# A change to a kernel

A Trainium2 kernel in raw Bass. Each change is traced through the code before it is run; then its result is given, and at the end why.

## The inputs

From the reference program:

~~~python
D_MODEL = 1024
BATCH = 1
SEQ = 1024
DEPTH = 1
N_META = 16
GRID_W = 64
BRANCH_W = D_MODEL // 2
D_MIX = 3 * BRANCH_W
NORM_EPS = 1e-6
NA_HD = 64
NA_HEADS = BRANCH_W // NA_HD
WIN_R = 8
WIN_C = 16
GLA_HEADS = 4
GLA_DV = BRANCH_W // GLA_HEADS
GLA_DK = GLA_DV // 2
GLA_KW = GLA_HEADS * GLA_DK
GLA_LR = 16
GLA_NORMALIZER = 16.0
GLA_CHUNK = 64
GLA_NORM_EPS = 1e-5
RW_N = 64
RW_HEADS = BRANCH_W // RW_N
RW_W_LORA = 64
RW_A_LORA = 64
RW_V_LORA = 32
RW_GN_EPS = 64e-5
CONV_W = 3
NA_COLS = 4 * BRANCH_W
GLA_COLS = 2 * GLA_KW + 2 * BRANCH_W + 2 * GLA_LR
RW_SHIFT_COLS = 3 * BRANCH_W + 2 * RW_W_LORA + 2 * RW_A_LORA
RW_COLS = RW_SHIFT_COLS + BRANCH_W
P_IN = NA_COLS + GLA_COLS + RW_COLS
_first_inputs = first_inputs
_narrow_inputs = first_inputs
DEPTH_2 = 2
N_MIXERS = 2
HEAD_DIM = 64
N_Q_HEADS = D_MODEL // HEAD_DIM
N_KV_HEADS = N_Q_HEADS // 4
GQA_GROUP = N_Q_HEADS // N_KV_HEADS
WINDOW = 128
BLOCK = 128
ROT_DIM = HEAD_DIM // 4
ROPE_THETA = 500000.0
def setup_inputs(seed=0):
    out = dict(first_inputs(seed))
    for name, value in second_inputs(seed + 1).items():
        if name != "x":
            out[name + "_2"] = value
    return out
def setup_inputs(seed=0):
    import zlib
    import numpy as np
    out = dict(_drawn_inputs(seed))
    spreads = {}
    factors = {'attn_sink_2': 64.0, 'lru_b_rgate_2': 55.421, 'lru_b_igate_2': 33.595}
    for name, (base, spread) in spreads.items():
        noise = np.random.default_rng([zlib.crc32(name.encode()), seed]).standard_normal(out[name].shape)
        drawn = base * np.exp(spread * noise) if base else spread * noise
        out[name] = __import__('jax').numpy.asarray(drawn.astype(out[name].dtype))
    for name, factor in factors.items():
        out[name] = (out[name] * factor).astype(out[name].dtype)
    return out
~~~

## The kernel

This version passes the check below. Parts that the changes do not touch are left out, as marked.

~~~python
from contextlib import ExitStack, contextmanager
import numpy as np
import concourse.bass as bass
from concourse import mybir
F32 = mybir.dt.float32
I32 = mybir.dt.int32
U32 = mybir.dt.uint32
ALU = mybir.AluOpType
ACT = mybir.ActivationFunctionType
AX = mybir.AxisListType
P = 128
D = 1024
KD = D // P
SEQ = 1024
META = 16
# ... lines 16 to 19 left out
NT = SEQ // P
# ... lines 21 to 28 left out
QUARTER = P // 4
# ... lines 30 to 37 left out
NE, FF, CAP = 16, 1024, 128
# ... lines 39 to 43 left out
        self.sem, self.n = sem, 0
    def up(self, by=1):
        self.n += by
        return self.sem, by
    def now(self):
        return self.sem, self.n
class Core:
    def __init__(self, nc, ctx):
        self.nc, self.phases = nc, 0
        self.constants_done = Tally(ctx.enter_context(nc.semaphore("constants_done")))
        self.first_in = [Tally(ctx.enter_context(nc.semaphore(f"first_in{i}"))) for i in range(2)]
# ... lines 55 to 58 left out
        self.swaps = [[Tally(ctx.enter_context(nc.semaphore(f"{name}{layer}"))) for name in ("gathered", "scattered")]
# ... lines 60 to 65 left out
    def sb(self, name, shape, dt=F32):
        return self.own(name, shape, dt)
    def sem(self, name):
        t = Tally(self.ctx.enter_context(self.nc.semaphore(f"{name}_{self.number}")))
        self.tallies.append(t)
        return t
# ... lines 72 to 82 left out
def beside(ap, step, at=1):
    dims = [list(d) for d in ap.ap]
    dims.insert(at, [step, 2])
    return bass.AP(tensor=ap.tensor, offset=ap.offset, ap=dims)
# ... lines 87 to 89 left out
        st = Stage(k, sb, ctx)
        yield st
        st.restart()
def constants(k, sb):
    gp, done = k.nc.gpsimd, k.constants_done
    c = {name: sb(name, [P, P], F32) for name in ("ident", "ones", "before", "after", "upto", "from")}
    c.update((name, sb(name, [P, CH], F32)) for name in ("upto64", "from64"))
# ... lines 97 to 103 left out
        gp.affine_select(out=ap, in_=ap, compare_op=ALU.is_ge, fill=0.0, base=base, pattern=[[col, cols]],
                         channel_multiplier=part).then_inc(*done.up())
# ... lines 106 to 115 left out
    def later():
# ... lines 117 to 128 left out
        for q in range(4):
            at = slice(QUARTER * q, QUARTER * q + NE)
            gp.wait_ge(*done.now())
            gp.tensor_tensor(fold[:, :], fold[:, :], c["ident"][:, at], ALU.add).then_inc(*done.up())
# ... lines 133 to 139 left out
def block_one_norm(k, c, ps, io, hnT, sb):
    nc = k.nc
    with stage(k, sb) as st:
# ... lines 143 to 148 left out
        g_in, zeroed, eps_set = st.sem("norm_g_in"), st.sem("hnT_zeroed"), st.sem("eps_set")
# ... lines 150 to 168 left out
        def gpsimd(gp):
            gp.memset(hnT[:, :, 0:M0], 0.0).then_inc(*zeroed.up())
# ... lines 171 to 205 left out
        def tensor(pe):
            pe.wait_ge(*k.ident_done)
            for i in range(n):
# ... lines 209 to 212 left out
                for b in range(KD):
                    t = pe.transpose(bank(i, b // 4)[:, (b % 4) * P:(b % 4) * P + r],
                                     xt[i][0:r, b * P:(b + 1) * P], c["ident"][0:r, 0:r])
# ... lines 216 to 223 left out
def project(pe, ps, w, src, spans, banks, out_rows=P):
# ... lines 225 to 239 left out
def attention_branch(k, c, ps, io, hnT, mix, sb):
    nc = k.nc
    with stage(k, sb) as st:
# ... lines 243 to 255 left out
        ahead, low = [t.now() for t in k.first_in], st.sem("gla_low_cleared")
# ... lines 257 to 288 left out
        at = {}
# ... lines 290 to 346 left out
        def images_gpsimd(gp):
            gp.wait_ge(mask_in.sem, 1)
            gp.wait_ge(biased.sem, 1)
            for p, rb in ((p, rb) for p in range(NP) for rb in range(4)):
                if p:
                    gp.wait_ge(maxed.sem, STEPS * (p - 1) + 2 * rb + 2)
                for f in range(2):
                    if rb in (1, 2):
                        gp.wait_ge(*imaged.now())
                        gp.tensor_tensor(middle[:, :, :], bias[:, f, p, 0:BIAS_ROWS - 1, :],
                                         mask[:, 3, 0:BIAS_ROWS - 1].unsqueeze(2).broadcast_to([P, BIAS_ROWS - 1, BIAS_COLS]),
                                         ALU.add).then_inc(*imaged.up())
                        gp.wait_ge(*imaged.now())
                    for x in range(3):
                        for line, row, count in ROWS[rb]:
                            rows = middle[:, row:row + count, :] if rb in (1, 2) else bias[:, f, p, row:row + count, :]
                            gp.tensor_tensor(image[f][rb][:, x, line:line + count, :], rows[:, :, BASE_AT[x]:BASE_AT[x] + WIDE],
                                             mask[:, x, :].unsqueeze(1).broadcast_to([P, count, WIDE]),
# ... lines 365 to 368 left out
        def load_bias(sp):
            rpb = bass.AP(io["rpb_padded"].tensor, RPB_PAD - BASE_AT[0],
# ... lines 371 to 412 left out
        def project_tensor(pe, kind, p, lo, hi):
            b, s = at[kind, p]
            if b < 2:
                pe.wait_ge(*ahead[b])
# ... lines 417 to 427 left out
        def turn_tensor(pe, p, i):
# ... lines 429 to 433 left out
            for j in range(4 * i, 4 * i + 4):
                x = pe.transpose(turn_bank(p, i)[:, (j % 4) * P:(j % 4 + 1) * P], vT[:, j // 5, 4 * (j % 5):4 * (j % 5) + 4, :].rearrange("p a b -> p (a b)"),
                                 c["ident"][:, :])
# ... lines 437 to 465 left out
        def turn_probs_tensor(pe, i):
            p, rb, w = item(i)
            pe.wait_ge(spread.sem, i + 1)
            for j in range(3):
                keys = P if j < 2 else tail(rb)
                x = pe.transpose(bank(i)[0:keys, j * P:(j + 1) * P], s_sb[i % 6][:, j * P:j * P + keys], c["ident"][:, :])
# ... lines 472 to 490 left out
        def turn_masks_tensor(pe):
            pe.wait_ge(*mask_built.now())
            for x in range(4):
                y = pe.transpose(ps[0][:, x * P:(x + 1) * P], maskT[:, x, :], c["ident"][:, :])
# ... lines 495 to 521 left out
        def span_scalar(ac, kind, p, j):
# ... lines 523 to 532 left out
            elif kind == K:
                out = kT[p % 2]
                ac.wait_ge(*cleared.now())
                if j == 0:
                    for line in META_LINES:
                        ac.activation(out[:, line * CH + META:line * CH + 3 * META].rearrange("p (i c) -> p i c", c=META),
                                      bank_of(s)[:, 0:META].unsqueeze(1).broadcast_to([P, 2, META]), ACT.Copy)
# ... lines 540 to 543 left out
            else:
                ac.wait_ge(*cleared.now())
                for x, first in enumerate(WINDOW):
                    if j == 0:
                        m = META_AT[KIND[x]]
                        ac.activation(vT[:, x, META_LINES[0]:NC + 2:NC - 3, m:m + META],
                                      bank_of(s)[:, 0:META].unsqueeze(1).broadcast_to([P, 2, META]), ACT.Copy)
                        pieces = [(META, 0, 4), (META + 4 * CH, 5, 1)]
                    else:
                        pieces = [(0, col // CH, w // CH)]
                    for start, line, count in pieces:
# ... lines 555 to 679 left out
    for d, at in ((0, 0), (1, CH - 1)):
# ... lines 681 to 696 left out
def gla_branch(k, c, ps, io, hnT, mix, sb):
    nc = k.nc
    with stage(k, sb) as st:
# ... lines 700 to 702 left out
        wv, w_low, ahead = st.sb("w_values", [P, KD, 2 * P]), low_rank(k), k.first_in[0].now()
        gd, up = st.sb("gla_gd", [48, COLS]), st.sb("gla_up", [48, 2 * P])
# ... lines 705 to 711 left out
        S = [st.sb(f"gla_state{d}", [P, NC + 2, P]) for d in range(2)]
# ... lines 713 to 814 left out
        def gd_tensor(pe):
            pe.wait_ge(*ahead)
# ... lines 817 to 850 left out
        def scores_tensor(pe, p, j):
# ... lines 852 to 865 left out
            for i, ch in enumerate(chunks_of(j)):
                for d in range(2):
                    for h in range(2):
                        if j:
                            x = pe.matmul(b[HALF[h], d, i, :], ke[d][HALF[h], tokens(ch)], qe[d][HALF[h], tokens(ch)])
                        y = pe.matmul(t[HALF[1 - h], d, i, :], ke[d][HALF[h], tokens(ch)], c["ident"][HALF[h], HALF[h]])
# ... lines 872 to 1091 left out
        def mask_vector(ve, p, j):
            ve.wait_ge(scored.sem, 4 * p + j)
            ve.tensor_tensor(A[:, :, RB * (j - 1):RB * j, :], ps[3][:, :].rearrange("p (d c t) -> p d c t", d=2, t=CH),
                             mask[:, :, :].unsqueeze(2).broadcast_to([P, 2, RB, CH]), ALU.mult).then_inc(*masked.up())
        def decay_vector(ve, p, j):
            n, first = len(chunks_of(j)), chunks_of(j)[0]
            for d in range(2):
# ... lines 1099 to 1101 left out
                ve.tensor_tensor(S[d][:, at:at + n, :], ps[5 + d][:, 0:n * P].rearrange("p (c v) -> p c v", v=P),
                                 dec[p][d][:, first:first + n].unsqueeze(2).broadcast_to([P, n, P]),
# ... lines 1104 to 1193 left out
def rwkv_branch(k, c, ps, io, hnT, mix, sb):
    nc = k.nc
    with stage(k, sb) as st:
        PAIRS, GROUPS, FULL = 4, 5, 4
        wb, ahead = k.first + [st.sb("w_block2", [P, KD, P])], [t.now() for t in k.first_in]
# ... lines 1199 to 1212 left out
        S, eps = st.sb("rw_state", [P, 2, CH]), st.sb("rw_eps", [P, 1])
# ... lines 1214 to 1300 left out
        def setup_gpsimd(gp):
# ... lines 1302 to 1321 left out
            for d in range(2):
                gp.tensor_tensor(ar_eye[d][:, :, sr], ar_eye[d][:, :, sr],
                                 eye[:, :].unsqueeze(1).broadcast_to([P, FULL, CH]), ALU.add).then_inc(*g.up())
# ... lines 1325 to 1347 left out
        def group_gpsimd(gp, G):
            L = Lane(G)
            gp.wait_ge(masked.sem, 4 * G + 4)
            for d in range(2):
                gp.tensor_tensor(L.TT[B_(d)], L.SC[B_(d), d, :, :, sa],
                                 eye[B_(d), :].unsqueeze(1).unsqueeze(1).broadcast_to([CH, 2, L.n, CH]),
# ... lines 1354 to 1400 left out
        def block_tensor(pe, i, banks, spans, parts=None, done=1):
            if i < 2:
                pe.wait_ge(*ahead[i])
# ... lines 1404 to 1509 left out
        def a_tensor(pe, G):
            L = Lane(G)
            pe.wait_ge(inv_masked.sem, G + 1)
            for i in range(L.n):
                for d in range(2):
                    x = pe.matmul(L.tall(2)[B_(d), :, i, :], AR[d][:, L.first[d] + i, sa], c["ident"][:, :])
            x.then_inc(*a_turned.up())
        def kb_tensor(pe, G):
            L = Lane(G)
            pe.wait_ge(masked.sem, 4 * G + 4)
            for d in range(2):
                for i in range(L.n):
                    for h in range(2):
                        x = pe.transpose(L.flat(h)[:, d, i, :], KB[d][HALF[h], L.first[d] + i, :], c["ident"][HALF[h], HALF[h]])
            x.then_inc(*kb_turned.up())
        def v_turn_tensor(pe, G):
            L = Lane(G)
            pe.wait_ge(a_copied.sem, G + 1)
            for i in range(L.n):
                for d in range(2):
                    at = CH * (L.first[d] + i)
                    x = pe.matmul(L.tall(2)[K_(d), :, i, :], v[:, at:at + CH], c["ident"][:, :])
# ... lines 1532 to 2032 left out
        def masks_vector(ve, G, d):
# ... lines 2034 to 2036 left out
            for h in range(2):
                ve.tensor_tensor(L.SC[:, d, h], L.bank[h][:, 0:L.n * P].rearrange("p (c t) -> p c t", t=P),
                                 mask[:, :].unsqueeze(1).broadcast_to([P, L.n, P]), ALU.mult).then_inc(*masked.up())
        def powers_vector(ve, G):
            L = Lane(G)
            ve.wait_ge(p0_made.sem, G + 1)
            ve.tensor_tensor(L.part(0).rearrange("p (u t) -> p u t", t=CH),
                             L.bank[2][:, 0:2 * L.n * CH].rearrange("p (u t) -> p u t", t=CH),
                             m_inv[1 if L.q else 0][:, :].unsqueeze(1).broadcast_to([P, 2 * L.n, CH]),
# ... lines 2046 to 2068 left out
        def qpd_vector(ve, G):
# ... lines 2070 to 2077 left out
            for d in range(2):
                ve.tensor_tensor(L.ds[:, d], L.flat(1)[:, d],
                                 dec[L.p % 2][d][:, L.cols(d)].unsqueeze(2).broadcast_to([P, L.n, CH]),
# ... lines 2081 to 2281 left out
def load_out_project(sp, src, blocks, w, wt, xt, src_in, w_in, taken, beside=lambda t: None):
# ... lines 2283 to 2308 left out
def block_one_out(k, ps, io, mix, X, sb):
    nc = k.nc
    with stage(k, sb) as st:
# ... lines 2312 to 2430 left out
        def sum_inputs(en, p):
            a11, a12, a21, a22 = (block(p, r, down) for r in range(2) for down in range(2))
            if p < 2:
                for b in range(BLOCKS):
                    en.wait_ge(mix_in[b].sem, 16)
            else:
                en.wait_ge(*((third_in.sem, 32) if p == 2 else (fourth_in.sem, 16)))
                if p == 2:
                    en.wait_ge(third_early.sem, 16)
            if p:
                en.wait_ge(made.sem, made_at(p - 1, "s1t1"))
            en.tensor_tensor(x_sum[:, 0], a21, a22, ALU.add).then_inc(*x_summed.up())
            en.wait_ge(x_summed.sem, x_summed_at(p, "s1"))
            if p:
                en.wait_ge(made.sem, made_at(p - 1, "s2t2"))
            en.tensor_tensor(x_sum[:, 1], x_sum[:, 0], a11, ALU.subtract).then_inc(*x_summed.up())
            en.wait_ge(x_summed.sem, x_summed_at(p, "s2"))
            en.tensor_tensor(x_sum[:, 3], a12, x_sum[:, 1], ALU.subtract).then_inc(*x_summed.up())
            if p:
                en.wait_ge(made.sem, made_at(p - 1, "s3t3"))
            en.tensor_tensor(x_sum[:, 2], a11, a21, ALU.subtract).then_inc(*x_summed.up())
# ... lines 2452 to 2571 left out
def transpose_x(nc, c, ps, X, xT, st, x_in=None):
    turned, even, odd = st.sem("x_turned"), st.sem("x_even_copied"), st.sem("x_odd_copied")
# ... lines 2574 to 2576 left out
    def tensor(pe):
        for i in range(2 * NT):
# ... lines 2579 to 2583 left out
            for b in range(4):
                m = pe.transpose(ps[i % 8][:, b * P:b * P + P], X[:, t, (4 * h + b) * P:(4 * h + b + 1) * P],
                                 c["ident"][:, :])
# ... lines 2587 to 2601 left out
def windowed_attention(k, c, ps, io, X, mix, sb):
    nc = k.nc
    with stage(k, sb) as st:
# ... lines 2605 to 2715 left out
        def tokens_of(s):
            return slice(512 * (ORDER[s] % 2), 512 * (ORDER[s] % 2) + 512)
# ... lines 2718 to 2721 left out
        def product_tensor(pe, s, lo, hi):
# ... lines 2723 to 2731 left out
            for d in range(lo, hi):
                w = wq[1][:, d, t % 2, :]
                x = pe.matmul(main_bank(s)[:, :], w, xT[:, d, tokens_of(s)], start=d == 0, stop=d == KD - 1)
# ... lines 2735 to 2816 left out
        def cos_vector(ve, s):
            ve.wait_ge(raw_copied.sem, s + 1)
            ve.tensor_tensor(part(ORDER[s]), raw[:, side(s)], cos[:, tokens_of(s)], ALU.mult).then_inc(*cosined.up())
        def sin_vector(ve, s):
            ve.wait_ge(turned.sem, s + 1)
            ve.tensor_tensor(tmp[:, side(s)], turn_bank(s)[:, :], sin[:, tokens_of(s)], ALU.mult).then_inc(*sined.up())
# ... lines 2823 to 2852 left out
        def join(ve, out, a, b, op=ALU.add):
            ve.tensor_tensor(out, a, b, op).then_inc(*joined.up())
        def join_raw(ve, s, a, b, op=ALU.add):
# ... lines 2856 to 2897 left out
        def tensor(pe):
            pe.wait_ge(rotated.sem, LATE)
            for i in range(STEPS):
# ... lines 2901 to 2911 left out
                if 2 <= i < n + 2:
                    u, qb, pair = items[i - 2]
                    for h in range(2):
                        pe.wait_ge(spread.sem, 2 * (i - 2) + h + 1)
                        for z in range(len(blocks_of(qb))):
                            x = pe.transpose(ps[2 * u + h][:, z * P:(z + 1) * P], s_sb[u][:, h, z * P:(z + 1) * P],
                                             c["ident"][:, :])
# ... lines 2919 to 3047 left out
        def gpsimd(gp):
            def set_sink(i):
                u, qb, pair = items[i]
                head = 8 * (pair // 4) + pair % 4
                gp.tensor_copy(s_sb[u][:, :, width(qb):width(qb) + 1],
                               sink[:, head:head + 5:4].unsqueeze(2)).then_inc(*sunk.up())
# ... lines 3054 to 3074 left out
def lru(k, c, ps, io, X, mix, sb):
    nc = k.nc
    with stage(k, sb) as st:
# ... lines 3078 to 3101 left out
        small_in, zeroed, series, grown = st.sem("l_small_in"), st.sem("l_zeroed"), st.sem("l_series"), st.sem("l_series_exp")
# ... lines 3103 to 3106 left out
        convolved, gated_in, gates = (st.sem(n) for n in ("convolved", "gates_in", "gates"))
# ... lines 3108 to 3129 left out
        def freed(use):
            n, i = divmod(use - 8, USES)
            if i >= 14:
                return gates.sem, GATED * n + i - 13
# ... lines 3134 to 3163 left out
        def setup_gpsimd(gp):
            gp.memset(raw[:, :, :], 0.0).then_inc(*zeroed.up())
            gp.wait_ge(*zeroed.now())
            gp.memset(eps[:, :], LN_EPS).then_inc(*zeroed.up())
        def setup_scalar(ac):
            ac.wait_ge(series.sem, 1)
            ac.activation(sm[0][:, :, :], sm[0][:, :, :], ACT.Exp).then_inc(*grown.up())
            ac.wait_ge(zeroed.sem, 2)
# ... lines 3172 to 3196 left out
        def sync(sp):
# ... lines 3198 to 3221 left out
            for t in range(NT):
                sp.dma_start(X[:, t, :], k.x_rows[t * P:(t + 1) * P, :]).then_inc(*x_again[t].up(16))
# ... lines 3224 to 3230 left out
        def tensor(pe):
# ... lines 3232 to 3279 left out
            pe.wait_ge(gates.sem, GATED * (N - 1) + 12)
# ... lines 3281 to 3315 left out
        def scalar(ac):
# ... lines 3317 to 3331 left out
            def gate_sigmoids(n, u):
# ... lines 3333 to 3336 left out
                for q, dst in enumerate((rr, ii)):
                    for j, (col, w) in enumerate(HALVES):
                        s = 2 * (2 * u + q) + j
                        ac.wait_ge(gated_in.sem, GATED * n + s + 1)
                        ac.activation(dst[u][:, col:col + w], bank(gate_use(n, s))[:, :], ACT.Sigmoid,
                                      bias=bg[:, q, z, 2 * n + x:2 * n + x + 1]).then_inc(*gates.up())
            def decay(n, u):
                x, z = lanes[u]
                rate = lam[:, z, 2 * n + x:2 * n + x + 1]
                ac.wait_ge(gates.sem, GATED * n + 4 * (u + 1))
# ... lines 3347 to 3396 left out
        def vector(ve):
# ... lines 3398 to 3455 left out
            def scale_in(n, u):
                ve.wait_ge(gates.sem, GATED * n + 4 * (u + 1))
# ... lines 3458 to 3658 left out
def moe(k, c, ps, io, layer, X, rows, out, sb):
    nc, core = k.nc, k
    with stage(k, sb) as st:
        x_rows, y_rows = rows
        k.x_rows = x_rows
        ring, second = st.sb("ring", [P, SLABS, 2, HALF_FF]), st.sb("m_second_ring", [P, 4, 2, HALF_FF])
        spare = k.first + [st.sb("m_spare2", [P, KD, P])]
        xg, xs, hs = st.sb("m_picked", [P, D]), st.sb("m_picked_T", [P, D]), st.sb("m_hidden_T", [P, FF])
        hid, ys, wr = st.sb("m_hidden", [P, FF]), st.sb("m_ys", [P, D]), k.router[layer]
        raw = [st.sb(f"m_logits{i}", [P, P]) for i in range(3)]
# ... lines 3669 to 3674 stand in the diff
        row0 = st.sb("m_row", [P, SEQ])
        rank, junk, chosen = st.sb("m_rank", [P, FAST, NT]), [st.sb(f"m_junk{i}", [P, 512]) for i in range(4)], st.sb("m_chosen", [P, NT, P])
# ... lines 3677 to 3692 stand in the diff
        mean, squared, varied, rooted, scaled, stored, out_done = (st.sem(n) for n in (
            "mean", "squared", "varied", "rooted", "scaled", "stored", "out_done"))
        last_added, last_chain, last_squared, last_rooted, last_done = (st.sem(n) for n in (
            "last_added", "last_chain", "last_squared", "last_rooted", "last_done"))
        dst, lst = x_rows if out is None else out[0], st.sb("m_last_stats", [P, 6])
# ... lines 3698 to 3700 left out
        SEVEN = range(FAST, NE - 1)
# ... lines 3702 to 3724 left out
        tokens_of = lambda e: spare[2][:, :, :].rearrange("p k t -> p (k t)") if e in SEVEN and e % 2 == 0 else xs[:, :]
        x_blocks = lambda e: tokens_of(e).rearrange("p (k t) -> p k t", t=P)
        x_sum = lambda i: chosen[:, 2 * i:2 * i + 2, :].rearrange("p a (b t) -> p (a b) t", t=CH)
        half_bank = lambda e, h: 2 * (1 - h if e == NE - 1 else h)
        first_bank = lambda e: ps[2 if e % 2 == 0 else 0]
# ... lines 3730 to 3735 stand in the diff
        t2 = lambda j: X[:, j, :]
# ... lines 3737 to 3745 left out
        def slab(e, i):
# ... lines 3747 to 3751 left out
            if i < 16:
                h, d = i // 8, i % 8
                w = io["moe_w_gate_up_2"][layer][e][d * P:(d + 1) * P, :]
# ... lines 3755 to 3760 stand in the diff
            def load_quarter(e, q):
# ... lines 3762 to 3770 left out
            for e in range(SEVEN[0] + 1):
# ... lines 3772 to 3775 left out
                for i in range(SLABS) if e < SEVEN[0] else range(16, 20):
                    if e:
                        sp.wait_ge(used.sem, used_at(e - 1, i + 1))
# ... lines 3779 to 3784 stand in the diff
                        sp.wait_ge(y_out[i].sem, 16 * NT // 4)
# ... lines 3786 to 3808 left out
        def spread_tensor(pe, x, t):
            pe.transpose(spread_bank(x, t), aff[:, t, x:x + 1].broadcast_to([P, P]), c["ident"][:, :]).then_inc(*spread[x].up())
# ... lines 3811 to 3815 left out
        def tensor(pe):
# ... lines 3817 to 3819 left out
            for k in range(NT + 2):
                if 1 <= k <= NT:
# ... lines 3822 to 3825 left out
                    for d in range(KD):
                        if d == 4:
                            pe.wait_ge(odd.sem, k)
                        q = slice(QUARTER * (d % 4), QUARTER * (d % 4) + QUARTER)
                        m = pe.matmul(ps[2 * u][q, 0:P], wr[:, d, :], spare[u][:, d, :], start=d < 4, stop=d >= 4)
                    m.then_inc(*logits.up())
                if k < NT:
# ... lines 3833 to 3835 left out
                    for b in range(KD):
                        m = pe.transpose(ps[2 * u + b // 4][:, (b % 4) * P:(b % 4) * P + P], X[:, k, b * P:(b + 1) * P],
                                         c["ident"][:, :])
# ... lines 3839 to 3844 left out
                if k >= 2:
# ... lines 3846 to 3852 left out
                    pe.transpose(ps[2 * u][0:NE, 0:P], aff[:, k - 2, 0:NE], c["ident"][:, :]).then_inc(*aff_turned.up())
# ... lines 3854 to 3859 left out
            list_tensor(pe, 0, ps[4])
# ... lines 3861 to 3867 stand in the diff
                m.then_inc(*x_turned.up())
            def turn_hidden(e, h):
                pe.wait_ge(acted.sem, 4 * e + 2 * h + 2)
                for b in range(4 * h, 4 * h + 4):
                    m = pe.transpose(ps[4 + b // 2 % 2][:, (2 * h + b % 2) * P:(2 * h + b % 2) * P + P],
                                     hid[:, b * P:(b + 1) * P], c["ident"][:, :])
                m.then_inc(*h_turned.up())
            def multiply(e, i, lhsT, banks):
                pe.wait_ge(*landed_at(e, i))
                for j in range(2):
                    m = pe.matmul(banks[j][:, :], lhsT[:, (i % 8) * P:(i % 8 + 1) * P], ring[:, i, j, :], start=i % 8 == 0,
# ... lines 3879 to 3887 stand in the diff
                    for j in range(4):
                        fours = weights(j).rearrange("p (b c i) -> p c b i", c=4, i=QUARTER)
                        for c4 in range(4):
                            m = pe.matmul(bank[QUARTER * c4:QUARTER * c4 + QUARTER, 256 * r:256 * r + 256],
                                          tokens_(j)[:, QUARTER * r:QUARTER * r + QUARTER], fours[:, c4, :, :],
# ... lines 3893 to 3900 left out
            def landed_all(e, q):
# ... lines 3902 to 3914 stand in the diff
                    pe.wait_ge(joined.sem, joined_at(e - 1, "21"))
# ... lines 3916 to 3919 left out
                product(first_bank(e), summed(0), weight(e, 1)).then_inc(*made.up())
# ... lines 3921 to 3928 stand in the diff
            def last_product(e):
# ... lines 3930 to 3932 left out
            def ahead(e):
# ... lines 3934 to 3948 stand in the diff
                    if d == 5:
# ... lines 3950 to 3957 left out
            turn_tokens(0)
            for e in range(NE):
                if e in SEVEN:
# ... lines 3961 to 3963 left out
                    last_product(e)
# ... lines 3965 to 3974 stand in the diff
                    pe.wait_ge(h_even.sem, odd_at(e, 0))
# ... lines 3976 to 3979 left out
                else:
                    pe.wait_ge(ranked[0].sem, 1)
                    pe.wait_ge(picked.sem, 4)
                for d in range(KD):
# ... lines 3984 to 3988 left out
                    if d == 1 and e == FAST - 1:
                        turn_top()
                    if d == 6 and e < SEVEN[0]:
                        turn_tokens(e + 1)
# ... lines 3993 to 3995 left out
        def scalar(ac):
# ... lines 3997 to 4019 left out
            def scaled_rows():
                for t in range(NT):
# ... lines 4022 to 4025 left out
                    ac.wait_ge(*grown.now())
# ... lines 4027 to 4033 stand in the diff
                    ac.activation(tokens_of(e)[:, 512:1024], ps[5][:, :], ACT.Copy).then_inc(*x_odd.up())
# ... lines 4035 to 4062 left out
            copy_tokens(0)
            scaled_rows()
# ... lines 4065 to 4075 stand in the diff
                    for h in range(2):
                        sigmoid(e, h)
                        copy_hidden(e, h)
                    copy_tokens(e + 1)
# ... lines 4080 to 4084 left out
                ac.wait_ge(picked.sem, 2 * min(e + 1, FAST + 1))
                ac.activation(ys[:, 0:512], ps[6][:, :], ACT.Copy, scale=gates[:, e:e + 1]).then_inc(*y_even.up())
                if e in SEVEN:
                    ac.activation(ys[:, 512:], ps[7][:, :], ACT.Copy, scale=gates[:, e:e + 1]).then_inc(*y_odd.up())
# ... lines 4089 to 4111 left out
            ac.activation(junk_row[1], xg[:, :], ACT.Square, bias=lst[:, 3:4], accum_out=lst[:, 4:5]).then_inc(*last_squared.up())
# ... lines 4113 to 4116 left out
        def count_vector(ve, x, t, first, last, op, weight, slot):
# ... lines 4118 to 4121 left out
            ve.scalar_tensor_tensor(junk[counted.n % 4][:, 0:n * P].rearrange("p (k j) -> p k j", j=P),
                                    row.rearrange("p (k j) -> p k j", j=P), aff[:, t, x:x + 1],
                                    weight[:, :].unsqueeze(1).broadcast_to([P, n, P]), op, ALU.mult,
# ... lines 4125 to 4145 left out
        def pick_vector(ve, x, bank):
            ve.wait_ge(listed[x].sem, 1)
            ve.tensor_scalar(tokens[:, x:x + 1], bank[:, NE:NE + 1], 0.25, None, ALU.add).then_inc(*picked.up())
            ve.tensor_copy(gates[:, x:x + 1], bank[:, x:x + 1]).then_inc(*picked.up())
        def vector(ve):
            ve.tensor_reduce(aff[:, 0, NE:], c["after"][:, :], AX.X, ALU.add).then_inc(*numbered.up())
            ve.wait_ge(*numbered.now())
            for t in range(1, NT):
                ve.tensor_scalar(aff[:, t, NE:], aff[:, 0, NE:], float(P * t), None, ALU.add).then_inc(*numbered.up())
            ve.wait_ge(zeroed.sem, FAST)
# ... lines 4156 to 4187 left out
            def round_of_eight(i):
                s = slice(8 * i, 8 * i + 8)
                ve.wait_ge(*(topped if i else aff_taken).now())
                ve.max(top[:, s], affT[:, :]).then_inc(*topped.up())
                ve.wait_ge(*topped.now())
                ve.max_index(at[:, s], top[:, s], affT[:, :]).then_inc(*topped.up())
                if i < CAP // 8 - 1:
                    ve.match_replace(affT[:, :], top[:, s], affT[:, :], -1.0).then_inc(*topped.up())
# ... lines 4196 to 4198 left out
            def copy_tokens(e):
                ve.wait_ge(x_turned.sem, e + 1)
                ve.tensor_copy(xs[:, 512:1024], ps[5][:, :]).then_inc(*x_odd.up())
            def sum_first(e, j):
# ... lines 4203 to 4208 stand in the diff
            def sum_second(e, j):
                ve.wait_ge(*landed_at(e, 8 + j))
# ... lines 4211 to 4221 left out
            def sum_tokens(e):
                a = x_blocks(e)
# ... lines 4224 to 4231 stand in the diff
                ve.wait_ge(x_summed.sem, x_summed_at(e, "s2"))
                ve.tensor_tensor(x_sum(3), a12, x_sum(2), ALU.subtract).then_inc(*x_summed.up())
# ... lines 4234 to 4242 left out
            def flip(e, r):
                if r == 0:
                    ve.wait_ge(used.sem, used_at(e - 1, SLABS))
                ve.wait_ge(acted.sem, 4 * e + 2 * r + 2)
# ... lines 4247 to 4252 stand in the diff
                ve.tensor_tensor(u2[:, :], ps[1][:, :], first_kept[:, :], ALU.add).then_inc(*joined.up())
# ... lines 4254 to 4258 left out
                ve.wait_ge(joined.sem, joined_at(e, "u4"))
# ... lines 4260 to 4265 stand in the diff
                ve.wait_ge(made.sem, made_at(e, "12b21"))
# ... lines 4267 to 4282 left out
                if e + 1 in SEVEN:
# ... lines 4284 to 4289 stand in the diff
                ve.tensor_tensor(hid[:, s], hid[:, s], ps[half_bank(e, h)][:, :], ALU.mult).then_inc(*acted.up())
# ... lines 4291 to 4295 left out
            def scale_out(e):
# ... lines 4297 to 4301 left out
                ve.wait_ge(picked.sem, 2 * min(e + 1, FAST + 1))
                ve.tensor_scalar(ys[:, 512:], ps[7][:, :], gates[:, e:e + 1], None, ALU.mult).then_inc(*y_odd.up())
# ... lines 4304 to 4313 left out
            copy_tokens(1)
# ... lines 4315 to 4319 left out
            copy_hidden(1, 0)
# ... lines 4321 to 4330 stand in the diff
            sum_pairs(SEVEN[0])
# ... lines 4332 to 4367 left out
            settle(5)
# ... lines 4369 to 4375 stand in the diff
                                        accum_out=lst[:, h:h + 1]).then_inc(*last_added.up())
# ... lines 4377 to 4383 left out
            ve.scalar_tensor_tensor(ys[:, :], xg[:, :], lst[:, 3:4], g, ALU.add, ALU.mult).then_inc(*last_chain.up())
            ve.wait_ge(*last_chain.now())
            ve.wait_ge(last_rooted.sem, 2)
# ... lines 4387 to 4400 stand in the diff
                gp.wait_ge(x_summed.sem, x_summed_at(e, "s1"))
                gp.tensor_tensor(x_sum(2), x_sum(0), a11, ALU.subtract).then_inc(*x_summed.up())
                gp.wait_ge(x_summed.sem, x_summed_at(e, "s2"))
                gp.tensor_tensor(x_sum(3), a12, x_sum(2), ALU.subtract).then_inc(*x_summed.up())
# ... lines 4405 to 4426 stand in the diff
                if e:
                    gp.wait_ge(scattered.sem, 16 * e)
                else:
                    for i in range(4):
# ... lines 4431 to 4437 stand in the diff
            gp.wait_ge(last_done.sem, 1)
            gp.wait_ge(out_done.sem, 16 * NT)
            gp.indirect_dma_start(dst[:, :], bass.IndirectOffsetOnAxis(ap=tokens[:, NE - 1:NE], axis=0), ys[:, :],
# ... lines 4441 to 4446 left out
        def norm_sync(sp):
# ... lines 4448 to 4456 left out
            if out is None:
                for t in range(NT):
                    sp.dma_start(X[:, t, :], x_rows[t * P:(t + 1) * P, :]).then_inc(*k.x_in[t].up(16))
# ... lines 4460 to 4486 left out
        ps = [ctx.enter_context(nc.psum_tensor(f"bank{i}", [P, 512], F32)) for i in range(8)]
# ... lines 4488 to 4532 left out
def kernel(**inputs):
# ... lines 4534 to 4541 left out
    rows = [nc.dram_tensor(name, (SEQ, D), F32, kind="Internal").ap() for name in ("x_rows", "y_rows")]
    program(nc, io, out, mix, rows)
    return _run(nc, [{f"in_{name}": a for name, a in arrays.items()}], core_ids=[0]).results[0]["out"]
~~~

## The check

Each version is built for the chip and then run in the instruction-level simulator with its race detector on. The run must end, and the outputs must be finite and agree with the reference within bounds. A version can fail by a data race, a semaphore race, a deadlock, NaN or inf, wrong values, a read of memory that it has not written, or a refusal by the build. The simulator fills memory that was never written with NaN and refuses most reads of bytes that still belong to an earlier tile.

## Change 1, to the kernel above

~~~diff
--- before.py
+++ after.py
@@ -3669,6 +3669,7 @@
         affT, top = st.sb("m_aff", [NE, SEQ]), st.sb("m_top", [NE, CAP])
         at, atf = st.sb("m_top_at", [NE, CAP], U32), st.sb("m_top_at_float", [NE, CAP])
         gates, tokens = st.sb("m_gates", [P, NE]), st.sb("m_tokens", [P, NE], I32)
+        pieces, piece_at = st.sb("m_pieces", [P, 4, NE], I32), st.sb("m_piece_at", [P, 1])
         stat, aff = [st.sb(f"m_st{i}", [P, 6]) for i in range(NT)], st.sb("m_aff_tiles", [P, NT, NE + 1])
         SLOTS, FAST = 4 + NT, 2
         places, counts = st.sb("m_places", [P, P]), [st.sb(f"m_counts{x}", [P, NT, SLOTS]) for x in range(FAST)]
@@ -3677,16 +3678,17 @@
         landed = [st.sem(f"slab_landed{i}") for i in range(SLABS + 4)]
         taken, brought, row_in = (st.sem(n) for n in ("logits_taken", "logits_turned", "row_in"))
         rows_saved, rows_out = k.rows_saved, (k.rows_out.sem, 16 * NT * (layer + 1))
+        pieces_out = st.sem("pieces_out")
         turned, even, odd, logits, maxed, exped, inverted, affed, aff_turned, aff_taken = (st.sem(n) for n in (
             "turned", "even_copied", "odd_copied", "logits", "maxed", "exped", "inverted", "affed", "aff_turned", "aff_taken"))
-        topped, top_turned, picked = st.sem("topped"), st.sem("top_turned"), st.sem("picked")
+        topped, top_turned, picked, pieced = st.sem("topped"), st.sem("top_turned"), st.sem("picked"), st.sem("pieced")
         zeroed, numbered, placed, places_in = (st.sem(n) for n in ("zeroed", "numbered", "places", "places_in"))
         spread, ranked, marked, listed = ([st.sem(f"{n}{x}") for x in range(FAST)] for n in (
             "spread", "ranked", "marked", "listed"))
         counted, first_counts = st.sem("counted"), sum((t > 0) + (t > 4) + 2 + t % 4 for t in range(NT)) + 4
         COUNTS = (first_counts, first_counts + 36)
         gathered, scattered = k.swaps[layer]
-        x_turned, x_even, x_odd = (st.sem(n) for n in ("x_turned", "x_even", "x_odd"))
+        x_turned, x_even, x_odd, x_flipped = (st.sem(n) for n in ("x_turned", "x_even", "x_odd", "x_flipped"))
         used, sig, acted, h_turned, h_even, h_odd, y_even, y_odd = (st.sem(n) for n in (
             "used", "sigmoid", "acted", "h_turned", "h_even", "h_odd", "y_even", "y_odd"))
         ln_in, y_in, total = st.sem("ln_in"), [st.sem(f"y_in{t}") for t in range(NT)], [st.sem(f"total{i}") for i in range(2)]
@@ -3730,6 +3732,7 @@
         third_bank = lambda e: ps[0 if e % 2 == 0 else 2]
         first_kept, u2, u3, c22 = junk
         c21, c12 = row0[:, 0:512], row0[:, 512:1024]
+        again = junk[3][0:NE, :]
         place = lambda e, i: SLABS + i if e in SEVEN and e % 2 == 0 and i < 4 else i
         slot = lambda e, i: (second[:, i, :, :] if place(e, i) >= SLABS else ring[:, i, :, :])
         quarter = lambda e, q, j: slot(e, 4 * q + j).rearrange("p x c -> p (x c)")
@@ -3755,6 +3758,19 @@
                 return w.rearrange("p (x c) -> p x c", x=2)[:, :, h * HALF_FF:(h + 1) * HALF_FF]
             w = io["moe_w_down_2"][layer][e][(i - 16) * P:(i - 15) * P, :]
             return w.rearrange("p (x c) -> p x c", x=2)
+        def gathered_at(e):
+            return 16 * (e + 1 + 3 * max(0, e - SEVEN[0]))
+        def wait_tokens(en, e):
+            if e <= SEVEN[0]:
+                en.wait_ge(x_even.sem, e + 1)
+                en.wait_ge(x_odd.sem, e + 1)
+            else:
+                en.wait_ge(x_flipped.sem, e - SEVEN[0])
+        def wait_turned(en, e):
+            if e <= SEVEN[0]:
+                en.wait_ge(x_turned.sem, e + 1)
+            else:
+                en.wait_ge(x_flipped.sem, e - SEVEN[0])
         def sync(sp):
             def load(e, i):
                 sp.dma_start(slot(e, i), slab(e, i)).then_inc(*landed[place(e, i)].up(16))
@@ -3779,6 +3795,12 @@
                     if i == 16 and e == SEVEN[0]:
                         sp.wait_ge(gathered.sem, 16 * (e + 1))
                     load(e, i)
+                if e == 0:
+                    for t in range(NT):
+                        for a in range(4):
+                            sp.dma_start(x_rows[t * P:(t + 1) * P, 256 * a:256 * a + 256].rearrange("p (b i) -> p b i", b=KD),
+                                         X[:, t, :].rearrange("p (b a i) -> p a b i", a=4, b=KD)[:, a, :, :]
+                                         ).then_inc(*pieces_out.up(16))
                 if e == 1:
                     sp.wait_ge(logits.sem, NT)
                     for i in range(2, 4):
@@ -3861,7 +3883,7 @@
             keep(24)
             pe.wait_ge(picked.sem, 2)
             def turn_tokens(e):
-                pe.wait_ge(gathered.sem, 16 * (e + 1))
+                pe.wait_ge(gathered.sem, gathered_at(e))
                 for b in range(KD):
                     m = pe.transpose(ps[4 + b // 4][:, (b % 4) * P:(b % 4) * P + P], xg[:, b * P:(b + 1) * P],
                                      c["ident"][:, :])
@@ -3879,9 +3901,11 @@
                                   stop=i % 8 == KD - 1)
                 m.then_inc(*used.up())
             def turn_top():
-                pe.wait_ge(topped.sem, 3 * CAP // 8)
+                pe.wait_ge(topped.sem, 3 * CAP // 8 + 1)
                 pe.wait_ge(acted.sem, 4 * (FAST - 1) + 2)
                 pe.transpose(ps[0][:, 0:NE], atf[:, :], c["ident"][0:NE, 0:NE])
+                for q in range(4):
+                    pe.transpose(ps[0][:, (2 + q) * NE:(3 + q) * NE], again[:, P * q:P * q + P], c["ident"][0:NE, 0:NE])
                 pe.transpose(ps[0][:, NE:2 * NE], top[:, :], c["ident"][0:NE, 0:NE]).then_inc(*top_turned.up())
             def product(bank, tokens_, weights):
                 for r in range(2):
@@ -3902,13 +3926,12 @@
                 for j in range(4):
                     pe.wait_ge(*landed_at(e, 4 * q + j))
             def first_product(e):
-                pe.wait_ge(x_even.sem, e + 1)
+                wait_tokens(pe, e)
                 landed_all(e, 0)
                 if e > SEVEN[0]:
                     pe.wait_ge(joined.sem, joined_at(e - 1, "22"))
                 product(first_bank(e), x_quarter(e, 0, 0), weight(e, 0)).then_inc(*made.up())
             def five_products(e):
-                pe.wait_ge(x_odd.sem, e + 1)
                 pe.wait_ge(x_summed.sem, x_summed_at(e, "s4"))
                 landed_all(e, 2)
                 if e > SEVEN[0]:
@@ -3921,8 +3944,6 @@
                 pe.wait_ge(w_summed.sem, w_summed_at(e, "t3_3"))
                 pe.wait_ge(x_summed.sem, x_summed_at(e, "s3"))
                 product(third_bank(e), summed(1), t3).then_inc(*made.up())
-                if e == SEVEN[0]:
-                    turn_tokens(e + 1)
                 pe.wait_ge(joined.sem, joined_at(e, "u4"))
                 landed_all(e, 3)
                 product(first_bank(e), x_quarter(e, 0, 1), weight(e, 3)).then_inc(*made.up())
@@ -3934,15 +3955,13 @@
                 if e in SEVEN:
                     first_product(e)
                     return
-                pe.wait_ge(x_even.sem, e + 1)
-                pe.wait_ge(x_odd.sem, e + 1)
+                wait_tokens(pe, e)
                 pe.wait_ge(joined.sem, joined_at(e - 1, "11"))
                 for d in range(EARLY - 1):
                     multiply(e, d, xs, ps[2:4])
             def eight_products(e):
                 if e < NE - 1:
-                    pe.wait_ge(x_even.sem, e + 1)
-                    pe.wait_ge(x_odd.sem, e + 1)
+                    wait_tokens(pe, e)
                 for d in range(EARLY if e == NE - 1 else 0, KD):
                     multiply(e, d, xs, ps[half_bank(e, 0):half_bank(e, 0) + 2])
                 for d in range(KD):
@@ -3965,10 +3984,6 @@
                     ahead(e + 1)
                     if e == NE - 2:
                         multiply(e + 1, EARLY - 1, xs, ps[2:4])
-                    if e + 2 < NE:
-                        pe.wait_ge(x_even.sem, e + 2)
-                        pe.wait_ge(x_odd.sem, e + 2)
-                        turn_tokens(e + 2)
                     pe.wait_ge(flipped.sem, 2 * (e - SEVEN[0]) + 2)
                 else:
                     eight_products(e)
@@ -4027,7 +4042,7 @@
                     ac.dma_start(y_rows[t * P:(t + 1) * P, :], x).then_inc(*y_out[t % 4].up(16))
             def copy_tokens(e):
                 ac.wait_ge(x_turned.sem, e + 1)
-                if e in SEVEN[:2] and e % 2 == 0:
+                if e == SEVEN[0]:
                     ac.wait_ge(y_out[0].sem, 16 * NT // 4)
                 ac.activation(tokens_of(e)[:, 0:512], ps[4][:, :], ACT.Copy).then_inc(*x_even.up())
                 if e == 0 or e >= SEVEN[0]:
@@ -4065,11 +4080,7 @@
             for e in range(NE - 1):
                 if e in SEVEN:
                     sigmoid_half(e, 0)
-                    if e == SEVEN[0]:
-                        copy_tokens(e + 1)
                     sigmoid_half(e, 1)
-                    if e + 2 < NE:
-                        copy_tokens(e + 2)
                     if e + 1 in SEVEN:
                         keep_first(e + 1)
                 else:
@@ -4203,6 +4214,7 @@
                 if e == SEVEN[0] and j == 0:
                     ve.wait_ge(grown.sem, NT)
                     ve.wait_ge(*rows_out)
+                    ve.wait_ge(pieces_out.sem, 4 * 16 * NT)
                 for q in (0, 1):
                     ve.wait_ge(*landed_at(e, 4 * q + j))
                 ve.tensor_tensor(quarter(e, 1, j), quarter(e, 1, j), quarter(e, 0, j), ALU.subtract).then_inc(*w_summed.up())
@@ -4224,8 +4236,7 @@
                 a11, a12, a21, a22 = (a[:, half_rows * right:half_rows * right + 4, tok[r]]
                                       for r in range(2) for right in range(2))
                 ve.wait_ge(listed[1].sem, 1)
-                ve.wait_ge(x_even.sem, e + 1)
-                ve.wait_ge(x_odd.sem, e + 1)
+                wait_tokens(ve, e)
                 ve.tensor_tensor(x_sum(0), a21, a22, ALU.add).then_inc(*x_summed.up())
                 ve.wait_ge(x_summed.sem, x_summed_at(e, "s1"))
                 ve.tensor_tensor(x_sum(2), x_sum(0), a11, ALU.subtract).then_inc(*x_summed.up())
@@ -4247,6 +4258,10 @@
                 ve.transpose(hs[:, :].rearrange("p (b g t) -> p g b t", b=KD, t=QUARTER)[:, 2 * r:2 * r + 2, :, :],
                              hid[:, 512 * r:512 * r + 512].rearrange("p (g b t) -> p g b t", g=2, t=QUARTER)
                              ).then_inc(*flipped.up())
+            def flip_tokens(e):
+                ve.wait_ge(gathered.sem, gathered_at(e))
+                ve.transpose(tokens_of(e).rearrange("p (b q t) -> p q b t", b=KD, q=4),
+                             xg[:, :].rearrange("p (q b t) -> p q b t", q=4, b=KD)).then_inc(*x_flipped.up())
             def join(e):
                 ve.wait_ge(made.sem, made_at(e, "s2t2"))
                 ve.wait_ge(kept.sem, e - SEVEN[0] + 1)
@@ -4260,6 +4275,8 @@
                 ve.tensor_tensor(c12, ps[3][:, :], c22[:, :], ALU.add).then_inc(*joined.up())
                 sum_fourth(e, 2)
                 sum_fourth(e, 3)
+                if e == SEVEN[0]:
+                    flip_tokens(e + 1)
                 ve.wait_ge(made.sem, made_at(e, "s3t3"))
                 ve.tensor_tensor(u3[:, :], third_bank(e)[:, :], u2[:, :], ALU.add).then_inc(*joined.up())
                 ve.tensor_tensor(c22[:, :], third_bank(e)[:, :], c22[:, :], ALU.add).then_inc(*joined.up())
@@ -4284,6 +4301,8 @@
                     for j in range(4):
                         sum_first(e + 1, j)
                     sum_pairs(e + 1)
+                if e + 2 < NE:
+                    flip_tokens(e + 2)
             def act(e, h):
                 s = slice(HALF_FF * h, HALF_FF * h + HALF_FF)
                 ve.wait_ge(sig.sem, 2 * e + h + 1)
@@ -4321,10 +4340,16 @@
             rounds(15, 16)
             ve.wait_ge(*topped.now())
             ve.tensor_copy(atf[:, :], at[:, :]).then_inc(*topped.up())
+            ve.tensor_copy(again[:, :].rearrange("p (q a i) -> p q a i", q=4, a=4),
+                           at[:, :].rearrange("p (q i) -> p q i", q=4).unsqueeze(2).broadcast_to([NE, 4, 4, QUARTER])
+                           ).then_inc(*topped.up())
             act(1, 1)
             ve.wait_ge(top_turned.sem, 1)
             ve.tensor_copy(tokens[:, FAST:], ps[0][:, FAST:NE]).then_inc(*picked.up())
-            ve.tensor_copy(gates[:, FAST:], ps[0][:, NE + FAST:2 * NE]).then_inc(*picked.up())
+            ve.tensor_copy(gates[:, FAST:], ps[0][:, NE:2 * NE][:, FAST:]).then_inc(*picked.up())
+            ve.wait_ge(zeroed.sem, FAST + 4)
+            ve.tensor_scalar(pieces[:, :, :], ps[0][:, 2 * NE:6 * NE].rearrange("p (q e) -> p q e", q=4), 4.0,
+                             piece_at[:, :], ALU.mult, ALU.add).then_inc(*pieced.up())
             copy_hidden(1, 1)
             for j in range(4):
                 sum_first(SEVEN[0], j)
@@ -4369,7 +4394,7 @@
             centre(7)
             settle(6)
             ve.wait_ge(used.sem, used_at(NE - 1, SLABS))
-            ve.wait_ge(gathered.sem, 16 * (NE + 1))
+            ve.wait_ge(gathered.sem, gathered_at(NE - 1) + 16)
             for h in range(2):
                 s = slice(512 * h, 512 * h + 512)
                 ve.scalar_tensor_tensor(xg[:, s], ps[6 + h][:, :], gates[:, e:e + 1], xg[:, s], ALU.mult, ALU.add,
@@ -4387,14 +4412,19 @@
             ve.scalar_tensor_tensor(ys[:, :], ys[:, :], lst[:, 5:6], b, ALU.mult, ALU.add).then_inc(*last_done.up())
         def gpsimd(gp):
             def gather(e):
+                if e > SEVEN[0]:
+                    for q in range(4):
+                        gp.indirect_dma_start(xg[:, 256 * q:256 * q + 256], None, x_rows.rearrange("t (a d) -> (t a) d", a=4),
+                                              bass.IndirectOffsetOnAxis(ap=pieces[:, q, e:e + 1], axis=0)
+                                              ).then_inc(*gathered.up(16))
+                    return
                 gp.indirect_dma_start(xg[:, :], None, rows_saved[:, :], bass.IndirectOffsetOnAxis(
                     ap=tokens[:, e:e + 1], axis=0)).then_inc(*gathered.up(16))
             def sum_tokens(e):
                 a = x_blocks(e)
                 a11, a12, a21, a22 = (a[:, half_rows * right:half_rows * right + 4, tok[r]]
                                       for r in range(2) for right in range(2))
-                gp.wait_ge(x_even.sem, e + 1)
-                gp.wait_ge(x_odd.sem, e + 1)
+                wait_tokens(gp, e)
                 if e > SEVEN[0]:
                     gp.wait_ge(made.sem, made_at(e - 1, "s3t3"))
                 gp.tensor_tensor(x_sum(0), a21, a22, ALU.add).then_inc(*x_summed.up())
@@ -4405,22 +4435,28 @@
                 gp.tensor_tensor(x_sum(1), a11, a21, ALU.subtract).then_inc(*x_summed.up())
             for x in range(FAST):
                 gp.memset(counts[x][:, :, :], 0.0).then_inc(*zeroed.up())
+            for a in range(4):
+                gp.wait_ge(*zeroed.now())
+                gp.memset(piece_at[QUARTER * a:QUARTER * a + QUARTER, :], float(a)).then_inc(*zeroed.up())
             gp.wait_ge(*rows_out)
             gp.wait_ge(picked.sem, 2)
             gather(0)
             for e in range(NE - 1):
                 if e < SEVEN[0]:
-                    gp.wait_ge(x_turned.sem, e + 1)
+                    wait_turned(gp, e)
                     gp.wait_ge(picked.sem, 2 * min(e + 2, FAST + 1))
                     gather(e + 1)
                 if e == SEVEN[0]:
-                    gp.wait_ge(x_turned.sem, e + 2)
+                    wait_turned(gp, e + 1)
                     gather(e + 2)
                 if e + 1 in SEVEN[1:]:
                     sum_tokens(e + 1)
                 ahead = 2 if e < SEVEN[0] else 3
                 if SEVEN[0] < e + ahead < NE:
-                    gp.wait_ge(x_turned.sem, e + ahead)
+                    wait_turned(gp, e + ahead - 1)
+                    if e + ahead == SEVEN[0] + 1:
+                        gp.wait_ge(pieced.sem, 1)
+                        gp.wait_ge(pieces_out.sem, 4 * 16 * NT)
                     gather(e + ahead)
                 gp.wait_ge(y_even.sem, e + 1)
                 gp.wait_ge(y_odd.sem, e + 1)
@@ -4431,7 +4467,7 @@
                         gp.wait_ge(y_out[i].sem, 16 * NT // 4)
                 gp.indirect_dma_start(y_rows[:, :], bass.IndirectOffsetOnAxis(ap=tokens[:, e:e + 1], axis=0), ys[:, :],
                                       None, compute_op=ALU.add).then_inc(*scattered.up(16))
-            gp.wait_ge(x_turned.sem, NE)
+            wait_turned(gp, NE - 1)
             gp.wait_ge(scattered.sem, 16 * (NE - 1))
             gp.indirect_dma_start(xg[:, :], None, y_rows[:, :], bass.IndirectOffsetOnAxis(
                 ap=tokens[:, NE - 1:NE], axis=0)).then_inc(*gathered.up(16))
~~~

### Trace

1. Hunks in order.
 - 3669: adds `pieces` [P,4,NE] I32 and `piece_at` [P,1].
 - 3677: new semaphores `pieces_out`, `pieced`, `x_flipped`.
 - 3730: `again = junk[3][0:NE, :]`.
 - 3755: `gathered_at`, `wait_tokens`, `wait_turned`.
 - 3779: SP writes `X` to `x_rows` in 32 DMAs.
 - 3861 to 3965: PE waits change, `turn_tokens` ends at expert 2, and `turn_top` gains four transposes into `ps[0]` columns 32 to 95.
 - 4027, 4065: scalar copies only up to expert 2.
 - 4203, 4224: vector waits change.
 - 4247 to 4284: `flip_tokens` is added and called for experts 3 to 15.
 - 4321: `again` and `pieces` are built.
 - 4369: the final `gathered` count.
 - 4387 to 4431: gpsimd gathers in quarters, four memsets, new waits.

2. Layout in DRAM. `"p (b a i) -> p a b i"` with a=4, b=8 gives i=32. Row t, columns 256a + 32b + i hold X[t, 128b + 32a + i]. Viewed as `(t a) d`, that block is row 4t + a, 256 wide. Each DMA has [128,8,32] on both sides, with 128-byte runs and partitions in dim 0. The shapes match.

3. Index build. `again[e, 128q + 32a + i] = at[e, 32q + i]`, from `.unsqueeze(2).broadcast_to([NE, 4, 4, QUARTER])`. Transposing `again[:, P*q:P*q+P]` puts it at partition 32a+i, column (2+q)*16+e. `tensor_scalar` then forms 4*token + `piece_at`, with `piece_at` = a on partitions 32a to 32a+31. The maximum is 4*1023+3 = 4095, exact in fp32 and inside the 4096 rows. The new PSUM operand is the only tensor input, read by VectorE, with output in SBUF: legal.

4. Gather and flip. For quarter q, partition 32a+i receives token(32q+i), features 128b+32a+i', at xg column 256q+32b+i'. The VectorE transpose works on 32×32 blocks, as the Trainium skill says in "VectorE: DVE Perf Modes". Its output view `"p (b q t) -> p q b t"` sends each block to column 128b+32q, so partition 32a+i', column 128b+32q+i holds feature 128b+32a+i' of slot 32q+i. The PE transposes produced exactly that layout: feature within block on the partition, 128b+slot on the column. Slots still agree with `gates` and `tokens`. Values agree.

5. `topped` count. Rounds give 3*16-1 = 47, `atf` makes 48, `again` makes 49. PE waits `3 * CAP // 8 + 1` = 49, so both copies are finished before their transposes. Both copies follow `ve.wait_ge(*topped.now())`, so `at` is complete.

6. Is `junk[3]` free? It was the scratch output of counts on VectorE; its next stated use is `c22`, in `join(2)`. Before that VectorE waits `top_turned` 1, raised by the last transpose of `turn_top`, and PE matmuls complete in order. The PE read is over. Counts for expert 1 must be done before its tokens are picked, hence before `act(1, 1)`. This closes.

7. `ps[0]` in `turn_top`. Expert 1 half 0 uses banks 0 and 1, and PE waits `acted` 6. VectorE reads columns 0 to 95 after `top_turned`. Can PE overwrite the bank before the `pieces` read? The next product there is `third_bank(2)` = ps[0], behind `w_summed_at(e, "t3_3")`, produced by VectorE work after `pieced`. Ordered. The transposes do not accumulate, so `first_mm` clearing bits across the bank harms nothing.

8. `piece_at`. gpsimd raises `zeroed` to 2, then 3 to 6; VectorE waits `FAST + 4` = 6. Written before read on all 128 partitions. Its old wait of 2 is still met after both count memsets.

9. `gathered` values. Gathers 0, 1, 2 give 48. Expert 3 gives 112 = 16*(4+3). Expert 4 gives 176. Expert 15 gives 16*(16+39) = 880, and the last y gather 896, matching `gathered_at(NE - 1) + 16`. Can a later gather fill an earlier count? Gather(3) waits `x_turned` 3, which follows the PE wait on 48; gather(4) waits `x_flipped` 1, which follows 112. The four pieces share one semaphore, but only their sum is waited. SP's wait of 48 is met only by gathers 0 to 2. Closed.

10. `pieces_out`. 8*4 DMAs of 16 make 512 = `4 * 16 * NT`. gpsimd waits for it before gather(3), and VectorE before `sum_first(2, 0)`, the stated gate before X becomes weight scratch `t2`. SP issues the stores after the e=0 loads, which need nothing from later experts. No cycle.

11. Does the `x_rows` write disturb another user? Experts 0 to 2 read `rows_saved`, whose definition is left out. The body holds both names and assigns `k.x_rows = x_rows` separately; no printed line makes them one tensor. This stays a residual doubt. At the end `dst` is `x_rows` in layer 0; the last pieced read, expert 15, precedes `flip_tokens(15)`, and the final normalisation by VectorE is later. In layer 1 `lru` reloaded X from `x_rows` before `moe` began.

12. gpsimd loop by hand.
 - e=0: x_turned 1, picked 4, gather(1).
 - e=1: x_turned 2, gather(2), then x_turned 3, pieced, pieces_out, gather(3), then y of 1.
 - e=2: x_flipped 1, gather(4), `sum_tokens(3)`, x_flipped 2, gather(5).
 - e=3: `sum_tokens(4)`, x_flipped 3, gather(6).
 - e=12: x_flipped 12, gather(15). End: x_flipped 13.
 Flips are 3 to 15, thirteen in all. xg is always flipped before it is overwritten.

13. Cycle? `flip_tokens(3)` sits in `join(2)` and needs gather(3), issued before gpsimd waits for y of expert 1. `flip_tokens(4)` ends `join(2)` and needs gather(4), behind y of expert 1, a down product earlier than the products `join(2)` awaits. `flip_tokens(6)` ends `join(4)`; gather(6) needs y of 2, s3t3 of 3 and flip(5), all earlier. `flip_tokens(15)` ends `join(13)` with gather(15) issued at e=12. No cycle in the printed lines.

14. Overwriting token buffers. flip(3) writes `xs`; expert 2 reads `spare[2]`, and the `made` wait of expert 2 puts expert 1's products behind it in PE order. flip(e+2) reuses the buffer of expert e; it follows `made_at(e, "12b21")` and the remaining joins, partly left out. gpsimd's `x_sum` reads are complete too, since the products waited `x_summed` s4 and s3.

15. Removed waits. `five_products` drops `x_odd`; `first_product` now waits both halves through `wait_tokens`. For e≥3 one transpose fills the whole buffer, so one count is enough. Expert 15: `x_flipped` 13. Scalar's removed copies match the removed `turn_tokens`, and `x_turned`, `x_even`, `x_odd` end at 3, as far as any new wait asks.

16. Weighing. Space grows by about 260 bytes per partition. The riskiest access is the flip into the live token buffer, closed by the `made` waits earlier in `join`; next is the reuse of `x_rows`, guarded by `pieces_out`, with the identity of `rows_saved` unseen. Layout, counts and ordering hold, so the forecast is that the version passes.

Verdict before the run: it passes the check (chance of passing: 77 in 100).

### Result

The version passed the check. It also gave the right result on a Trainium2 chip.

## Why change 1 passed

A near version failed with a data race:

~~~text
RaceCondition: Serialization hazard (Pool instruction with Q7 core 2 writing SBUF partitions 32-47 then Pool instruction with Q7 core 0 writing SBUF partitions 32-47): the earlier instruction is Pool instruction #480 and engine Pool is only synchronized with Pool instructions through #477 when the current instruction issues; two Q7 cores both reading, or both writing, the same 16 SBUF partitions at the same time can corrupt data and hang the Pool engine (seen on trn2 hardware). Make the Pool engine wait for the earlier instruction's completion before it issues the current one.
Earlier instruction:
[cut]
~~~

From that version to this one:

~~~diff
--- before.py
+++ after.py
@@ -4437,4 +4437,5 @@
                 gp.memset(counts[x][:, :, :], 0.0).then_inc(*zeroed.up())
             for a in range(4):
+                gp.wait_ge(*zeroed.now())
                 gp.memset(piece_at[QUARTER * a:QUARTER * a + QUARTER, :], float(a)).then_inc(*zeroed.up())
             gp.wait_ge(*rows_out)
~~~

The version holds in its most fragile new place, the four Pool memsets of `piece_at`, because each is preceded by `gp.wait_ge(*zeroed.now())`. The memsets cover partitions 0-31, 32-63, 64-95 and 96-127. In a Pool compute instruction the Q7 cores are counted from the operand's start partition, so partitions 32-47 belong to core 2 in the 128-partition `gp.memset(counts[x][:, :, :], 0.0)` and to core 0 in the memset that starts at 32.

The near version lacks only that wait. Its message names core 2, then core 0, both writing partitions 32-47, with Pool synchronized only through #477 while the earlier instruction is #480. The pair is likely the last `counts` memset and the `piece_at` memset with `a` = 1. The tensors differ; the conflict is over partitions and cores, not bytes.

With the wait, `zeroed` must reach 2, 3, 4 and 5 before the four memsets, so both `counts` memsets and each earlier `piece_at` memset are complete. The message states the two-cores rule. The skill's GPSIMD page agrees that consecutive Pool instructions are no barrier between cores, though its example is a stale read. The passing run includes the chip; the near version on a chip is not run.

The trace in hindsight. The forecast was right, but no step closed the risk that the near version shows. Step 8 checked `piece_at` only for "Written before read on all 128 partitions" and the count 6; it neither mentioned the wait ahead of each memset nor asked which core serves partition 32. Step 7 has one false phrase: "VectorE reads columns 0 to 95". With `FAST` = 2 it reads 2 to 15 and 18 to 95; the ordering argument stands. The other counts recompute: 49, 112, 176, 880, 896, 512, thirteen flips, 260 bytes. Steps 7 and 14 rested partly on left-out lines for the order of `t3_3` and the rest of the join, and step 11 on the unseen definition of `rows_saved`. The passing runs showed no fault at those places.

To carry over. When a change adds Pool compute instructions that start at a partition other than 0, count the Q7 cores from each start and check for a completion wait or an explicit drain against every earlier Pool instruction in which another core touches the same 16 partitions in the same way (both reading, or both writing), even in another tensor.
